# A change to a kernel

A Trainium2 kernel in raw Bass. Each change is traced through the code before it is run; then its result is given, and at the end why.

## The inputs

From the reference program:

~~~python
D_MODEL = 1024
BATCH = 1
SEQ = 512
DEPTH = 2
DEC_BATCH = 1
DEC_SEQ = 32
PAST_LEN = 256
CHUNK = 64
D_MIX = D_MODEL
D_POOL = D_MIX // 4
POOL_WINDOWS = (2, 4, 8, 16)
POOL_GROUP = D_POOL // len(POOL_WINDOWS)
POOL_HIST = max(POOL_WINDOWS) - 1
D_CONF = (D_MIX - D_POOL) // 2
CONF_WIDTH = 31
D_SC = D_MIX - D_POOL - D_CONF
SC_WIDTH = 3
D_IN = D_POOL + 2 * D_CONF + 3 * D_SC
PEER_HEADS = 8
PEER_NKEYS = 128
PEER_EXPERTS = PEER_NKEYS * PEER_NKEYS
PEER_TOPK = 16
PEER_DKEY = 128
PEER_DHALF = PEER_DKEY // 2
PEER_BLOCK = 128
EPS = 1e-6
kernel_name = 'hybrid_pool_conformer_shortconv_peer_step'
_drawn_inputs = setup_inputs
def setup_inputs(seed: int = 0) -> dict:
    key = jax.random.key(seed)
    ks = jax.random.split(key, 24)
    def nrm(k, shape, scale):
        return jax.random.normal(k, shape, jnp.float32) * scale
    return {
        'x_prompt': nrm(ks[0], (BATCH, SEQ, D_MODEL), 1.0),
        'x_sample': nrm(ks[1], (DEC_BATCH, DEC_SEQ, D_MODEL), 1.0),
        'state_pool': nrm(ks[2], (DEPTH, DEC_BATCH, POOL_HIST, D_POOL), 1.0),
        'state_dwconv': nrm(ks[3], (DEPTH, DEC_BATCH, CONF_WIDTH - 1, D_CONF), 0.5),
        'state_shortconv': nrm(ks[4], (DEPTH, DEC_BATCH, SC_WIDTH - 1, D_SC), 1.0),
        'g_mix': 1.0 + nrm(ks[5], (DEPTH, D_MODEL), 0.02),
        'w_in': nrm(ks[6], (DEPTH, D_MODEL, D_IN), D_MODEL ** -0.5),
        'w_pool': nrm(ks[7], (DEPTH, len(POOL_WINDOWS), POOL_GROUP, POOL_GROUP), POOL_GROUP ** -0.5),
        'pool_scale': 1.0 + nrm(ks[8], (DEPTH, D_POOL), 0.02),
        'w_dw': nrm(ks[9], (DEPTH, CONF_WIDTH, D_CONF), CONF_WIDTH ** -0.5),
        'b_dw': nrm(ks[10], (DEPTH, D_CONF), 0.02),
        'ln_g': 1.0 + nrm(ks[11], (DEPTH, D_CONF), 0.02),
        'ln_b': nrm(ks[12], (DEPTH, D_CONF), 0.02),
        'w_sc': nrm(ks[13], (DEPTH, SC_WIDTH, D_SC), SC_WIDTH ** -0.5),
        'w_out': nrm(ks[14], (DEPTH, D_MIX, D_MODEL), D_MIX ** -0.5),
        'g_ffn': 1.0 + nrm(ks[15], (DEPTH, D_MODEL), 0.02),
        'w_q': nrm(ks[16], (DEPTH, D_MODEL, PEER_HEADS * PEER_DKEY), D_MODEL ** -0.5),
        'sub_keys': nrm(ks[17], (DEPTH, PEER_HEADS, 2, PEER_NKEYS, PEER_DHALF), PEER_DHALF ** -0.5),
        'expert_u': nrm(ks[18], (DEPTH, PEER_EXPERTS, D_MODEL), D_MODEL ** -0.5),
        'expert_v': nrm(ks[19], (DEPTH, PEER_EXPERTS, D_MODEL), PEER_HEADS ** -0.5),
        'g_final': 1.0 + nrm(ks[20], (D_MODEL,), 0.02),
    }
def setup_inputs(seed=0):
    import zlib
    import numpy as np
    out = dict(_drawn_inputs(seed))
    spreads = {}
    factors = {'ln_b': 2.804, 'g_final': 2.953}
    for name, (base, spread) in spreads.items():
        noise = np.random.default_rng([zlib.crc32(name.encode()), seed]).standard_normal(out[name].shape)
        drawn = base * np.exp(spread * noise) if base else spread * noise
        out[name] = __import__('jax').numpy.asarray(drawn.astype(out[name].dtype))
    for name, factor in factors.items():
        out[name] = (out[name] * factor).astype(out[name].dtype)
    return out
~~~

## The kernel

This version passes the check below. Parts that the changes do not touch are left out, as marked.

~~~python
import math
from contextlib import ExitStack
import concourse.bass as bass
from concourse import mybir
ALU = mybir.AluOpType
ACT = mybir.ActivationFunctionType
AX = mybir.AxisListType
F32 = mybir.dt.float32
U32 = mybir.dt.uint32
I32 = mybir.dt.int32
P = 128
RING = 13
GROUP = 8
TICKS = 42
EPS = 1e-6
LOWEST = -3.0e38
NORM, NORM_ROWS, TURN_X, HT_SET, PROJ_A, PROJ_B, GATE_SIGMOID, HISTORY, GLU = 0, 1, 2, 3, 4, 6, 6, 6, 7
CONV, PROJ_C, POOLING, SH_COPY, POOL_MIX, POOL_KEEP, SHORT, MEAN, CENTRE = 8, 8, 9, 9, 10, 11, 12, 12, 13
OUT_A, OUT_B, SQUARE, VAR, SCALE, SILU, REPEAT, OUT_C, STATES, X1 = 13, 14, 14, 15, 16, 17, 18, 18, 19, 19
STD2, NORM2, TURN_X1, HT2_SET, QUERY, SCORES, ROUTE, FINISH, LOAD_X = 20, 21, 22, 23, 24, 26, 27, 39, 24
# ... lines 21 to 40 left out
def build(nc, A, O):
    DEPTH, D = A["g_mix"].shape
    SEQ, LS = A["x_prompt"].shape[1], A["x_sample"].shape[1]
    DP, DC, DSC = A["state_pool"].shape[3], A["state_dwconv"].shape[3], A["state_shortconv"].shape[3]
    HP, HC, HS = A["state_pool"].shape[2], A["state_dwconv"].shape[2], A["state_shortconv"].shape[2]
    NE = A["expert_u"].shape[1]
    HEADS, NK, DH = A["sub_keys"].shape[1], A["sub_keys"].shape[3], A["sub_keys"].shape[4]
    TOPK = 16
    KPICK = HEADS * TOPK
    DC8 = D // P
    CP, CC, CS = DP // P, DC // P, DSC // P
    D_IN = DP + 2 * DC + 3 * DSC
    WINDOWS = (2, 4, 8, 16)
    TILES = SEQ // P + 1
    ITEMS = len(ORDER)
    COPIES = P // LS
    SPICK = KPICK // COPIES
# ... lines 58 to 69 left out
        return COPIES if is_sample(m) else 1
    def outputs_state(m):
        return ORDER[m][1] >= TILES - 2
    def state_count(m):
# ... lines 74 to 79 stand in the diff
        if not t0 <= tick < t1:
            return range(0)
        whole = sum(weight[t0:t1])
        return range(*(lo + math.floor((hi - lo) * sum(weight[t0:t]) / whole + 1e-9) for t in (tick, tick + 1)))
# ... lines 84 to 90 left out
        both = [((i + 0.5) / len(part), p, key) for p, part in enumerate((some, others)) for i, key in enumerate(part)]
        return [key for _, _, key in sorted(both)]
    FETCHES = [key for n in range(ITEMS + 1) for tick in range(TICKS) for key in merged(u_at(n, tick), v_at(n, tick))]
    AT = {key: i for i, key in enumerate(FETCHES)}
    assert len(AT) == sum(picks(v) + width(v) for v in range(ITEMS))
    def landed(engine, key):
        engine.wait_ge(s_row[AT[key] % RING], 16 * (AT[key] // RING + 1))
# ... lines 98 to 105 left out
    GROUPS = [(v, g) for v in range(ITEMS) for g in range(width(v) // GROUP)]
    def groups_at(n, tick):
        after = v_at(n, tick + 1) if tick + 1 < TICKS else v_at(n + 1, 0)
# ... lines 109 to 125 left out
    with ExitStack() as ctx:
# ... lines 127 to 130 left out
        def sem(name):
            return ctx.enter_context(nc.semaphore(name))
        w_in = sb("w_in_sb", [P, DC8, D_IN])
        w_out = sb("w_out_sb", [P, DC8, D])
        w_q = sb("w_q_sb", [P, DC8, D])
        keys = sb("keys", [P, HEADS, NK])
        rows = sb("rows", [P, RING, D])
        xb = sb("x_mix", [P, D])
        x_out = sb("x_out", [P, D])
        hT = sb("hT", [P, DC8, P])
# ... lines 141 to 143 left out
        zbuf = sb("zbuf", [P, CC, HC + P])
        ubuf = sb("ubuf", [P, CP, HP + P])
# ... lines 146 to 155 left out
        ident = sb("ident", [P, P])
# ... lines 157 to 160 left out
        chan = sb("chan", [P, DEPTH, CC, HC + 1 + 3 + HS + 1])
        gain = sb("gain", [P, DEPTH, 2 * DC8 + CP])
# ... lines 163 to 167 left out
        keys_1 = nc.dram_tensor("keys_1", [P, HEADS * NK], F32).ap()
        NCH = HC + 1 + 3 + HS + 1
        TAP, BIAS, LNG, LNB, STAP = 0, HC + 1, HC + 2, HC + 3, HC + 4
        upper = work[:, 0:1024]
        zc = work[:, 0:384].rearrange("p (c t) -> p c t", c=CC)
        sig = work[:, 384:768].rearrange("p (c t) -> p c t", c=CC)
        lnstd = work[:, 384:512]
        win_a = work[:, 384:384 + CP * (HP + P)].rearrange("p (c t) -> p c t", c=CP)
        win_b = work[:, 672:672 + CP * (HP + P)].rearrange("p (c t) -> p c t", c=CP)
# ... lines 177 to 182 stand in the diff
        tv = work[:, 1024:1088].rearrange("p (h q k) -> p h q k", h=2, q=2)
        ti = work[:, 1088:1152].bitcast(U32).rearrange("p (h q k) -> p h q k", h=2, q=2)
        tif = work[:, 1152:1216].rearrange("p (h q k) -> p h q k", h=2, q=2)
# ... lines 186 to 190 left out
        psA, psB, psH, acc = ps("psA"), ps("psB"), ps("psH"), ps("acc")
        def tri(ap):
            return ap.rearrange("p (c t) -> p c t", t=P)
        p_u, p_val, p_gate = tri(psB[:, 0:256]), tri(psB[:, 256:640]), tri(psB[:, 640:1024])
        p_sh, p_sb = tri(psA[:, 0:384]), tri(psA[:, 384:768])
# ... lines 196 to 201 stand in the diff
        STATE_CHUNKS = [(ubuf, c, HP) for c in range(CP)] + [(zbuf, c, HC) for c in range(CC)] + \
# ... lines 203 to 209 stand in the diff
        s_wpz = sem("w_pool_cleared")
        s_wp = sem("w_pool_loaded")
        s_kld = sem("keys_loaded")
        s_ktT = sem("keys_turned")
        s_kset = sem("keys_set")
        s_k1 = sem("second_keys_copied")
        s_k1st = sem("second_keys_stored")
        s_k1ld = sem("second_keys_loaded")
        s_win = [sem(f"w_in_loaded_{j}") for j in range(4)]
        s_wout = sem("w_out_loaded")
        s_wq = sem("w_q_loaded")
        s_pA = sem("first_projection_made")
# ... lines 222 to 224 left out
        s_qry = sem("queries_made")
        s_sc2 = sem("last_scores_made")
# ... lines 227 to 234 left out
        s_hT = sem("hT_set")
        s_sig = sem("gate_sigmoid")
        s_z = sem("glu_set")
# ... lines 238 to 247 left out
        s_yp = sem("yT_pool_set")
        s_yb = sem("yT_conf_set")
        s_yc = sem("yT_short_set")
# ... lines 251 to 260 left out
        s_hT2 = sem("ffn_hT_set")
        s_h = sem("h_turned_back")
        s_qT = sem("queries_copied")
        s_sc = sem("first_scores_made")
# ... lines 265 to 282 left out
        dve_step = sem("dve_step")
# ... lines 284 to 288 left out
        def x_source(m):
# ... lines 290 to 293 left out
            return A["x_prompt"][0, m * P:(m + 1) * P, :]
        def x_loads(m):
            return 16 * sum(loads(i) for i in range(m + 1))
        def final_column(v):
            return 4 + 2 * (5, 6, 7, 8, 9).index(v)
        @block.sync
# ... lines 300 to 314 stand in the diff
                                 A["w_in"][l, 2 * j * P:(2 * j + 2) * P, :].rearrange("(c p) n -> p c n", p=P))\
                        .then_inc(s_win[j], 16)
            def load_w_out(l):
                sp.dma_start(w_out[:, :, :], A["w_out"][l].rearrange("(c p) n -> p c n", p=P)).then_inc(s_wout, 16)
            def load_w_q(l):
                sp.dma_start(w_q[:, :, :], A["w_q"][l].rearrange("(c p) n -> p c n", p=P)).then_inc(s_wq, 16)
            def load_keys():
                for l in range(DEPTH):
                    sp.dma_start(rows[:, 2 + l, :].rearrange("p (h q d) -> p h q d", h=HEADS, q=2),
                                 A["sub_keys"][l].rearrange("h q n d -> n h q d")).then_inc(s_kld, 16)
            def load_w_pool(l):
                sp.wait_ge(s_wpz, 1)
                for g in range(len(WINDOWS)):
                    r = 64 * (g % 2)
                    sp.dma_start(w_pool[r:r + 64, g // 2, r:r + 64], A["w_pool"][l, g]).then_inc(s_wp, 16)
# ... lines 330 to 338 left out
            def load_states(m):
                l = layer(m)
                sp.wait_ge(s_idsT, m)
                sp.dma_start(upper[0:HP, 0:DP], A["state_pool"][l, 0]).then_inc(s_hst, 16)
                sp.dma_start(upper[0:HC, DP:DP + DC], A["state_dwconv"][l, 0]).then_inc(s_hst, 16)
                sp.dma_start(upper[0:HS, DP + DC:D], A["state_shortconv"][l, 0]).then_inc(s_hst, 16)
            def store_states(m):
                l, o = layer(m), "sample" if is_sample(m) else "prompt"
                sp.wait_ge(s_nsc, state_count(m))
                sp.dma_start(O["new_pool_" + o][l, 0], upper[0:HP, 0:DP]).then_inc(s_nso, 16)
                sp.dma_start(O["new_dwconv_" + o][l, 0], upper[0:HC, DP:DP + DC]).then_inc(s_nso, 16)
                sp.dma_start(O["new_shortconv_" + o][l, 0], upper[0:HS, DP + DC:D]).then_inc(s_nso, 16)
# ... lines 351 to 359 stand in the diff
                    sp.wait_ge(s_x1, m + 1)
# ... lines 361 to 366 stand in the diff
                        sp.wait_ge(s_xost, 16 * i)
                    else:
                        sp.wait_ge(s_k1st, 16)
                    sp.wait_ge(s_xst, 16 * (v + 1))
                    sp.dma_start(x_out[0:width(v), :], x_mid[rows_of(v), :]).then_inc(s_xo, 16)
                for i, v in sums_at(n, tick):
                    if X_PLAN[i][0] == "sum":
                        sp.wait_ge(s_yend, v + 1)
                        sp.dma_start(x_mid[rows_of(v), :], x_out[0:width(v), :]).then_inc(s_xost, 16)
                for i, v in norms_at(n, tick):
                    sp.wait_ge(s_fin, NORMS.index(v) + 1)
                    k = ORDER[v][1]
                    dst = O["y_sample"][0] if is_sample(v) else O["y_prompt"][0, k * P:(k + 1) * P, :]
                    sp.dma_start(dst, x_out[0:width(v), :]).then_inc(s_xost, 16)
                if n == SWITCH:
                    before = sum(layer(m) == 0 for m in range(ITEMS))
                    if tick == SWITCH_W_IN:
                        sp.wait_ge(s_pC, before)
                        load_w_in(1)
                        sp.wait_ge(s_ya, before)
                        load_w_pool(1)
                    if tick == SWITCH_W_OUT:
# ... lines 389 to 395 stand in the diff
                        sp.dma_start(keys[:, :, :].rearrange("p h n -> p (h n)"), keys_1).then_inc(s_k1ld, 16)
                if (n, tick) == (ITEMS - 1, 1):
                    sp.wait_ge(s_xst, 16 * ITEMS)
                    sp.wait_ge(s_xn2, ITEMS)
                    sp.dma_start(xb[:, :], A["g_final"].rearrange("(a d) -> a d", a=1).partition_broadcast(P))\
# ... lines 401 to 407 stand in the diff
            load_w_q(0)
            for tick in range(TICKS):
                mixer(0, tick)
            for n in range(ITEMS + 2):
                for tick in range(TICKS):
# ... lines 413 to 419 left out
        def _(pool):
            nc.gpsimd.memset(w_pool[:, :, :], 0.0).then_inc(s_wpz, 1)
            nc.gpsimd.memset(ident[:, :], 0.0).then_inc(s_const, 1)
# ... lines 423 to 426 left out
            for at, (kind, m, i) in enumerate(FETCHES):
                j = at % RING
                if kind == "u":
                    if is_sample(m) and i == 0:
                        pool.wait_ge(s_ids, 4 * m + 4)
                    elif i % SPICK == 0:
                        pool.wait_ge(s_ids, 4 * m + i // SPICK + 1)
                    table, index = eu, ids[:, i:i + 1]
                else:
                    if i == 0:
# ... lines 437 to 442 stand in the diff
                                             in_offset=bass.IndirectOffsetOnAxis(ap=index, axis=0))\
                    .then_inc(s_row[j], 16)
        @block.scalar
        def _(act):
            steps = [0]
            def step(ins):
                ins.then_inc(act_step, 1)
                steps[0] += 1
            def settle():
                act.wait_ge(act_step, steps[0])
            def rms_std(src, junk, out, n, done):
                step(nc.scalar.activation(junk, src, ACT.Square, accum_out=stat[0:n, out:out + 1]))
                settle()
                nc.scalar.activation(stat[0:n, out + 1:out + 2], stat[0:n, out:out + 1], ACT.Sqrt,
                                     bias=eps[0:n, :], scale=1.0 / D).then_inc(done, 1)
            def norm_rows(m, col, inverted, done):
# ... lines 459 to 461 left out
                nc.scalar.activation(xn, xb[:, :], ACT.Copy, scale=stat[:, col + 1:col + 2]).then_inc(done, 1)
            def keep_keys():
                act.wait_ge(s_ktT, 1)
                nc.scalar.copy(keys[:, :, :].rearrange("p h n -> p (h n)"), acc[:, :]).then_inc(s_kset, 1)
                nc.scalar.copy(x_out[:, :], psH[:, :]).then_inc(s_k1, 1)
            def mixer(m, tick):
                l = layer(m)
# ... lines 469 to 477 stand in the diff
                    norm_rows(m, 0, s_inv1, s_xn)
                if tick == GATE_SIGMOID:
                    act.wait_ge(s_pA, m + 1)
                    nc.scalar.activation(sig[:, :, 0:L], p_gate[:, :, 0:L], ACT.Sigmoid).then_inc(s_sig, 1)
                if tick == SH_COPY:
                    act.wait_ge(s_pC, m + 1)
                    nc.scalar.copy(shc[:, :, 0:L], p_sh[:, :, 0:L]).then_inc(s_sh, 1)
                if tick == POOL_KEEP:
                    act.wait_ge(s_ya, m + 1)
                    for c in range(CP):
                        step(nc.scalar.activation(yT[:, c, 0:L], p_ya[:, c, 0:L], ACT.Copy,
                                                  scale=gain[:, l, 2 * DC8 + c:2 * DC8 + c + 1]))
# ... lines 490 to 497 stand in the diff
                    act.wait_ge(s_var, m + 1)
                    nc.scalar.activation(lnstd[:, 0:L], p_var[:, 0:L], ACT.Sqrt, bias=eps[:, :],
                                         scale=1.0 / DC).then_inc(s_lstd, 1)
                if tick == SILU:
                    act.wait_ge(s_xhat, m + 1)
                    for c in range(CC):
                        step(nc.scalar.activation(yT[:, CP + c, 0:L], zc[:, c, 0:L], ACT.Silu,
                                                  bias=chan[:, l, c, LNB:LNB + 1], scale=chan[:, l, c, LNG:LNG + 1]))
                    settle()
                    act.sem_inc(s_yb, 1)
                if tick == STD2:
                    act.wait_ge(s_x1, m + 1)
                    rms_std(xb[:, :], psA[:, :], 2, P, s_std2)
# ... lines 511 to 517 stand in the diff
                        nc.scalar.copy(qT[:, 4 * q:4 * q + 4, :], tri(psB[:, 512 * q:512 * q + 512]))\
                            .then_inc(s_qT, 1)
                if tick == FINISH:
                    act.wait_ge(s_e, m + 1)
# ... lines 522 to 526 left out
            def keep_coefficients(n):
                act.wait_ge(s_cturn, n + 1)
                nc.scalar.copy(coefT[:, n % 2, 0:width(n)], psH[:, 0:width(n)]).then_inc(s_cT, 1)
            def lay_out(v, g):
                k = GROUPS.index((v, g))
                act.wait_ge(s_cT, v + 1)
                if k >= 2:
                    u, before = GROUPS[k - 2]
                    done(act, ("v", u, GROUP * (before + 1) - 1))
                dst, src = laid[:, k % 2 * GROUP:(k % 2 + 1) * GROUP], coefT[:, v % 2, :]
                if is_sample(v):
                    src = src[:, g * GROUP:(g + 1) * GROUP]
                else:
                    dst = dst.rearrange("p (b a) -> p b a", a=4)
                    src = src.rearrange("p (a b) -> p b a", a=4)[:, g * GROUP // 4:(g + 1) * GROUP // 4, :]
                nc.scalar.copy(dst, src).then_inc(s_strip, 1)
            def final_std(i, v):
                n = width(v)
                if X_PLAN[i][0] == "both":
                    act.wait_ge(s_yend, v + 1)
# ... lines 547 to 555 stand in the diff
                        gelu_of(v)
                    for v in ended(n, tick, TURN):
                        keep_coefficients(v)
                    for i, v in norms_at(n, tick):
                        final_std(i, v)
                    if n + 1 < ITEMS:
                        mixer(n + 1, tick)
                    for v, g in groups_at(n, tick):
                        lay_out(v, g)
        @block.tensor
        def _(pe):
            def turn(out, in_, n=P):
# ... lines 568 to 585 stand in the diff
                last.then_inc(s_ktT, 1)
            def project_out(m, c, start, stop):
                pe.wait_ge(s_wout, 16 * (layer(m) + 1))
                for half in (0, 512):
                    last = nc.tensor.matmul(psA[:, half:half + 512], yT[:, c, :], w_out[:, c, half:half + 512],
                                            start=start, stop=stop)
                if stop:
                    last.then_inc(s_mix, 1)
            def project(m, dst, first, k):
                pe.wait_ge(s_win[k // 2], 16 * (layer(m) + 1))
                for c in range(DC8):
                    o = first + c * P
                    last = nc.tensor.matmul(dst[:, c * P:c * P + width(m)], w_in[:, k, o:o + P], hT[:, k, 0:width(m)],
                                            start=k == 0 and c % 4 == 0, stop=k == DC8 - 1, skip_group_check=True)
                return last
            def mixer(m, tick):
                l = layer(m)
                L = width(m)
                if tick == NORM:
                    if is_sample(m):
                        pe.wait_ge(s_hst, 48 * samples(m))
                        for i, (_, _, n) in enumerate(STATE_CHUNKS):
                            last = turn(psB[:, i * 32:i * 32 + n], upper[0:n, i * P:(i + 1) * P], n)
# ... lines 609 to 618 left out
                for first, dst, o, made in ((PROJ_A, psB, 0, s_pA), (PROJ_B, psA, D, s_pB)):
                    if tick in (first, first + 1):
                        for k in range(4 * (tick - first), 4 * (tick - first) + 4):
                            last = project(m, dst, o, k)
                            if k < DC8 - 1:
                                yield
                        if tick == first + 1:
                            last.then_inc(made, 1)
                if tick == PROJ_C:
                    pe.wait_ge(s_z, m + 1)
                    for k in range(DC8):
                        last = nc.tensor.matmul(p_sc2[:, 0, 0:L], w_in[:, k, 2 * D:D_IN], hT[:, k, 0:L],
                                                start=k == 0, stop=k == DC8 - 1)
                    last.then_inc(s_pC, 1)
                if tick == POOL_MIX:
                    pe.wait_ge(s_wp, 16 * (l + 1) * len(WINDOWS))
                    pe.wait_ge(s_pd, m + 1)
                    for c in range(CP):
                        last = nc.tensor.matmul(p_ya[:, c, 0:L], w_pool[:, c, :], pdif[:, c, 0:L],
# ... lines 638 to 645 stand in the diff
                        last = nc.tensor.matmul(p_mean[:, 0:L], ones[:, :], zc[:, c, 0:L],
                                                start=c == 0, stop=c == CC - 1)
                    last.then_inc(s_mean, 1)
                if tick == OUT_A:
                    pe.wait_ge(s_yc, m + 1)
                    project_out(m, 0, True, False)
# ... lines 652 to 657 left out
                if tick == VAR:
                    pe.wait_ge(s_sq, m + 1)
                    for c in range(CC):
                        last = nc.tensor.matmul(p_var[:, 0:L], ones[:, :], sig[:, c, 0:L],
                                                start=c == 0, stop=c == CC - 1)
                    last.then_inc(s_var, 1)
# ... lines 664 to 680 left out
                if tick == TURN_X1:
# ... lines 682 to 684 left out
                    for c in range(DC8):
                        last = turn(psB[:, c * P:(c + 1) * P], xn[:, c * P:(c + 1) * P])
                    last.then_inc(s_t2, 1)
                if tick in (QUERY, QUERY + 1):
                    if tick == QUERY:
                        pe.wait_ge(s_hT2, m + 1)
                        pe.wait_ge(s_wq, 16 * (l + 1))
                    for k in range(4 * (tick - QUERY), 4 * (tick - QUERY) + 4):
                        for h in range(HEADS):
                            last = nc.tensor.matmul(psB[:, h * P:(h + 1) * P], w_q[:, k, h * P:(h + 1) * P], hT[:, k, :],
                                                    start=k == 0 and h % 4 == 0, stop=k == DC8 - 1,
                                                    skip_group_check=True)
                        if k < DC8 - 1:
                            yield
                    if tick == QUERY + 1:
                        last.then_inc(s_qry, 1)
                if tick == SCORES:
                    if l == 0:
                        pe.wait_ge(s_kset, 1)
                    else:
# ... lines 705 to 711 stand in the diff
                                o = 512 * half + NK * (h % 4)
                                last = nc.tensor.matmul(dst[:, o:o + NK], qT[r, h, :], keys[r, h, :],
                                                        start=True, stop=True)
                        last.then_inc(made, 1)
                if tick == FINISH:
                    pe.wait_ge(s_idf, m + 1)
                    turn(psA[:, 0:L], idf[0:L, :], L).then_inc(s_iT, 1)
            def turn_h(n):
                if n:
                    pe.wait_ge(s_cT, n)
                pe.wait_ge(s_hT2, n + 1)
                for c in range(DC8):
                    last = turn(psH[:, c * P:(c + 1) * P], hT[:, c, :])
                last.then_inc(s_h, 1)
            def turn_coefficients(n):
                pe.wait_ge(s_coef, n + 1)
                if is_sample(n):
                    for q in range(COPIES):
                        r = slice(q * LS, (q + 1) * LS)
                        last = nc.tensor.matmul(psH[r, 0:LS], coef[r, 0:SPICK], ident[r, r], start=True, stop=True)
                else:
                    last = turn(psH[:, 0:P], coef[:, :])
                last.then_inc(s_cturn, 1)
            def add_tokens(some):
                for half in (0, 512):
                    for _, v, i in some:
                        at = AT["v", v, i]
# ... lines 739 to 746 left out
                        first = (k % 2 * GROUP + i % GROUP + 1) * LS - 1 - b
                        last = nc.tensor.matmul(acc[LS * a:LS * (a + 1), half:half + 512], strip[:, first:first + LS],
                                                rows[:, at % RING, half:half + 512], start=b == 0, stop=b == LS - 1,
# ... lines 750 to 762 stand in the diff
                        turn_coefficients(v)
                    if tick == TURN_H and n + 1 < ITEMS:
                        turn_h(n + 1)
                    tokens = v_at(n, tick)
                    some = 2 if u_at(n, tick) else 4
# ... lines 768 to 775 left out
        def _(dve):
            steps = [0]
            def step(ins):
                ins.then_inc(dve_step, 1)
                steps[0] += 1
            def settle(back=0):
                if steps[0] > back:
                    dve.wait_ge(dve_step, steps[0] - back)
# ... lines 784 to 786 left out
            def consts():
# ... lines 788 to 791 left out
                dve.sem_inc(s_ones, 1)
                dve.wait_ge(s_const, 3)
                chain(nc.vector.tensor_copy(iota_f[:, :], iota_i[:, :]))
                for g, w in enumerate(WINDOWS):
                    r = slice(64 * (g % 2), 64 * (g % 2) + 64)
                    step(nc.vector.tensor_scalar(rcnt[r, g // 2, :], iota_f[r, 0:TOPK], 1.0, float(w),
# ... lines 798 to 812 stand in the diff
                return nc.vector.tensor_tensor(
                    hT[:, :, :], ps_src[:, :].rearrange("p (c t) -> p c t", t=P),
# ... lines 815 to 827 stand in the diff
                        else:
                            step(nc.vector.scalar_tensor_tensor(out=zc[:, c, 0:L], in0=z, scalar=w,
                                                                in1=zc[:, c, 0:L], op0=ALU.mult, op1=ALU.add))
            def histories(m):
                for buf, h in ((zbuf, HC), (ubuf, HP), (mbuf, HS)):
                    if first_tile(m):
                        chain(nc.vector.memset(buf[:, :, 0:h], 0.0))
                    elif not is_sample(m):
                        chain(nc.vector.tensor_copy(buf[:, :, 0:h], buf[:, :, P:P + h]))
                yield
            def pool_windows(m):
                L = width(m)
# ... lines 840 to 891 left out
            def top16(some):
                back = len(some) - 1
                n = 512 // len(some)
                rest = [left[:, i * n:i * n + values.shape[-1]] for i, (values, _, _) in enumerate(some)]
                for values, out_v, _ in some:
                    step(nc.vector.max(out_v[:, 0:8], values))
                for values, out_v, out_i in some:
                    settle(back)
                    step(nc.vector.max_index(out_i[:, 0:8], out_v[:, 0:8], values))
                yield
                for (values, out_v, _), r in zip(some, rest):
                    step(nc.vector.match_replace(r, out_v[:, 0:8], values, LOWEST))
                yield
                for (_, out_v, _), r in zip(some, rest):
                    settle(back)
                    step(nc.vector.max(out_v[:, 8:16], r))
                for (_, out_v, out_i), r in zip(some, rest):
                    settle(back)
                    step(nc.vector.max_index(out_i[:, 8:16], out_v[:, 8:16], r))
                settle()
# ... lines 912 to 919 stand in the diff
                                  for o in (512 * half + NK * (2 * (pair % 2) + h),)])
                chain(nc.vector.tensor_copy(tif[:, :, :, :], ti[:, :, :, :]))
            def top_sums(m, pair):
                for h in range(2):
                    step(nc.vector.tensor_tensor(
                        cand[:, h, :, :], tv[:, h, 0, :].unsqueeze(2).to_broadcast([P, TOPK, TOPK]),
                        tv[:, h, 1, :].unsqueeze(1).to_broadcast([P, TOPK, TOPK]), ALU.add))
                settle()
                yield from top16([(cand[:, h, :, :].rearrange("p a b -> p (a b)"),
# ... lines 929 to 988 left out
            def mixer(m, tick):
                l, L = layer(m), width(m)
# ... lines 991 to 993 left out
                if tick == HT_SET:
                    if is_sample(m):
# ... lines 996 to 998 left out
                        step(nc.vector.tensor_copy(zbuf[:, :, 0:HC], ph[:, CP:CP + CC, 0:HC]))
                        step(nc.vector.tensor_copy(mbuf[:, :, 0:HS], ph[:, CP + CC:DC8, 0:HS]))
                        settle()
                        dve.sem_inc(s_hist, 1)
                        yield
# ... lines 1004 to 1012 stand in the diff
                    dve.sem_inc(s_z, 1)
                if tick == POOLING:
                    yield from pool_windows(m)
                    yield
# ... lines 1017 to 1022 stand in the diff
                    yield from short_conv(m)
                if tick == CENTRE:
                    dve.wait_ge(s_mean, m + 1)
                    nc.vector.scalar_tensor_tensor(
                        out=zc[:, :, 0:L], in0=p_mean[:, 0:L].unsqueeze(1).to_broadcast([P, CC, L]),
                        scalar=-1.0 / DC, in1=zc[:, :, 0:L], op0=ALU.mult, op1=ALU.add).then_inc(s_d, 1)
# ... lines 1029 to 1034 left out
                if tick == REPEAT and is_sample(m):
# ... lines 1036 to 1038 left out
                    dve.sem_inc(s_yr, 1)
# ... lines 1040 to 1069 left out
            def take_row(n, r):
# ... lines 1071 to 1074 left out
                nc.vector.tensor_tensor_reduce(rows[:, j, :], rows[:, j, :], psH[:, :], 1.0, 0.0,
                                               ALU.mult, ALU.add, dots[:, r:r + 1]).then_inc(s_free[j], 1)
            def take_sums(i, v):
# ... lines 1078 to 1080 left out
                nc.vector.tensor_tensor(x_out[0:n, :], acc[0:n, :], x_out[0:n, :], ALU.add).then_inc(s_yend, 1)
            def final_norm(v):
                n, col = width(v), final_column(v)
                dve.wait_ge(s_gfin, 16)
                dve.wait_ge(s_fstd, NORMS.index(v) + 1)
                chain(invert_std(col, n))
# ... lines 1087 to 1093 stand in the diff
                for tick in range(TICKS):
                    for i, v in sums_at(n, tick):
                        take_sums(i, v)
# ... lines 1097 to 1112 left out
def kernel(**inputs):
# ... lines 1114 to 1119 left out
    for name in _INS:
        a = _np.ascontiguousarray(inputs[name])
        arrays[f"in_{name}"] = a
        ins[name] = nc.dram_tensor(f"in_{name}", a.shape, _mybir.dt.from_np(a.dtype), kind="ExternalInput").ap()
# ... lines 1124 to 1126 left out
    for _ in range(2):
# ... lines 1128 to 1134 left out
~~~

## The check

Each version is built for the chip and then run in the instruction-level simulator with its race detector on. The run must end, and the outputs must be finite and agree with the reference within bounds. A version can fail by a data race, a semaphore race, a deadlock, NaN or inf, wrong values, a read of memory that it has not written, or a refusal by the build. The simulator fills memory that was never written with NaN and refuses most reads of bytes that still belong to an earlier tile.

## Change 1, to the kernel above

~~~diff
--- before.py
+++ after.py
@@ -74,6 +74,10 @@
         return sum(outputs_state(i) for i in range(m + 1))
     def samples(m):
         return sum(is_sample(i) for i in range(m + 1))
+    def queried(m):
+        return m + HEADS // 2
+    def copied(m, q):
+        return 2 * m + 3 + q
     def above(m):
         return ORDER.index((layer(m) - 1, ORDER[m][1]))
     def share(weight, t0, t1, lo, hi, tick):
@@ -177,6 +181,8 @@
         pdif = work[:, 960:1216].rearrange("p (c t) -> p c t", c=CP)
         shc = yT[:, CP + CC:DC8, :]
         qT = work[:, 0:1024].rearrange("p (h t) -> p h t", t=P)
+        prod = rows[:, 5:9, :].rearrange("p r d -> p (r d)")[:, 0:(HC + 1) * P].rearrange("p (k t) -> p k t", t=P)
+        qT0 = rows[:, RING - 1, :].rearrange("p (h t) -> p h t", t=P)
         cand = work[:, 0:512].rearrange("p (h a b) -> p h a b", h=2, a=TOPK)
         left = work[:, 512:1024]
         onehot = [work[:, o:o + 512].rearrange("p (h s m) -> p h s m", h=2, s=TOPK) for o in (0, 512)]
@@ -196,6 +202,7 @@
         p_sc01, p_sc2 = tri(psA[:, 768:1024]), tri(psB[:, 0:128])
         p_mean, p_var = psB[:, 768:896], psB[:, 896:1024]
         p_ya = tri(psB[:, 512:768])
+        p_u0, p_c2 = tri(acc[:, 0:256]), acc[:, 512:640]
         TAPS = HC // CONV_TICKS + 1
         def taps_of(tick):
             return range(TAPS * (tick - CONV), min(TAPS * (tick - CONV + 1), HC + 1))
@@ -203,7 +210,13 @@
                        [(mbuf, c, HS) for c in range(CS)]
         s_const = sem("consts_made")
         s_ones = sem("vector_consts_made")
-        s_prm = sem("params_loaded")
+        s_prm = sem("taps_loaded")
+        s_gn = sem("gains_loaded")
+        s_gnT = sem("gains_turned")
+        s_gnS = sem("gains_stored")
+        s_u0 = sem("first_u_made")
+        s_p2 = sem("first_tap_products_made")
+        s_c2 = sem("first_tap_sums_made")
         s_prmT = sem("params_turned")
         s_prmS = sem("params_stored")
         s_gfin = sem("g_final_loaded")
@@ -300,15 +313,16 @@
         def _(sp):
             def load_params():
                 for l in range(DEPTH):
+                    for name, r, n in (("g_mix", 0, DC8), ("g_ffn", DC8, DC8), ("pool_scale", 2 * DC8, CP)):
+                        sp.dma_start(rows[r:r + n, 1, l * P:(l + 1) * P],
+                                     A[name][l].rearrange("(c p) -> c p", p=P)).then_inc(s_gn, 16)
+                for l in range(DEPTH):
                     taps = rows[0:NCH, 0, l * DC:(l + 1) * DC]
                     sp.dma_start(taps[TAP:TAP + HC + 1, :], A["w_dw"][l]).then_inc(s_prm, 16)
                     sp.dma_start(taps[BIAS:BIAS + 1, :], A["b_dw"][l:l + 1, :]).then_inc(s_prm, 16)
                     sp.dma_start(taps[LNG:LNG + 1, :], A["ln_g"][l:l + 1, :]).then_inc(s_prm, 16)
                     sp.dma_start(taps[LNB:LNB + 1, :], A["ln_b"][l:l + 1, :]).then_inc(s_prm, 16)
                     sp.dma_start(taps[STAP:NCH, :], A["w_sc"][l]).then_inc(s_prm, 16)
-                    for name, r, n in (("g_mix", 0, DC8), ("g_ffn", DC8, DC8), ("pool_scale", 2 * DC8, CP)):
-                        sp.dma_start(rows[r:r + n, 1, l * P:(l + 1) * P],
-                                     A[name][l].rearrange("(c p) -> c p", p=P)).then_inc(s_prm, 16)
             def load_w_in(l):
                 for j in range(4):
                     sp.dma_start(w_in[:, 2 * j:2 * j + 2, :],
@@ -351,9 +365,6 @@
             def mixer(m, tick):
                 if tick == 0 and is_sample(m):
                     load_states(m)
-                if m == 0 and tick == SQUARE:
-                    sp.wait_ge(s_k1, 1)
-                    sp.dma_start(keys_1, x_out[:, :]).then_inc(s_k1st, 16)
                 if tick == STD2 and outputs_state(m):
                     store_states(m)
                 if tick == X1:
@@ -361,6 +372,9 @@
                     sp.dma_start(x_mid[rows_of(m), :], xb[0:width(m), :]).then_inc(s_xst, 16)
                 if tick == LOAD_X and m + 1 < ITEMS:
                     load_x(m + 1)
+                if tick == LOAD_X and m == 0:
+                    sp.wait_ge(s_k1, 1)
+                    sp.dma_start(keys_1, x_out[:, :]).then_inc(s_k1st, 16)
             def edges(n, tick):
                 for i, v in loads_at(n, tick):
                     if i:
@@ -389,7 +403,7 @@
                         sp.wait_ge(s_mix, before)
                         load_w_out(1)
                     if tick == SWITCH_W_Q:
-                        sp.wait_ge(s_qry, before)
+                        sp.wait_ge(s_qry, queried(before - 1))
                         load_w_q(1)
                         sp.wait_ge(s_sc2, before)
                         sp.wait_ge(s_k1st, 16)
@@ -401,7 +415,6 @@
                         .then_inc(s_gfin, 16)
             load_x(0)
             load_params()
-            load_w_in(0)
             load_keys()
             load_w_pool(0)
             load_w_out(0)
@@ -437,6 +450,8 @@
                         pool.wait_ge(s_idsT, m + 1)
                     a, b = place(m, i)
                     table, index = ev, idsT[:, m % 2, LS * a + b:LS * a + b + 1]
+                if at == RING - 1:
+                    pool.wait_ge(s_sc2, 1)
                 if at >= RING:
                     pool.wait_ge(s_free[j], at // RING)
                 nc.gpsimd.indirect_dma_start(out=rows[:, j, :], out_offset=None, in_=table[:, :],
@@ -469,9 +484,7 @@
                 L = width(m)
                 if tick == NORM:
                     act.wait_ge(s_x, x_loads(m))
-                    if m == 0:
-                        act.wait_ge(s_prmS, 2)
-                    else:
+                    if m:
                         act.wait_ge(s_idsT, m)
                     rms_std(xb[:, :], psA[:, :], 0, P, s_std1)
                 if tick == NORM_ROWS:
@@ -490,8 +503,6 @@
                     settle()
                     act.sem_inc(s_yp, 1)
                 if tick == SQUARE:
-                    if m == 0:
-                        keep_keys()
                     act.wait_ge(s_d, m + 1)
                     nc.scalar.activation(sig[:, :, 0:L], zc[:, :, 0:L], ACT.Square).then_inc(s_sq, 1)
                 if tick == VAR:
@@ -511,7 +522,7 @@
                 if tick == NORM2:
                     norm_rows(m, 2, s_inv2, s_xn2)
                 if tick == SCORES:
-                    act.wait_ge(s_qry, m + 1)
+                    act.wait_ge(s_qry, queried(m))
                     if outputs_state(m):
                         act.wait_ge(s_nso, 48 * state_count(m))
                     for q in range(2):
@@ -547,9 +558,31 @@
                 else:
                     act.wait_ge(s_xo, 16 * (i + 1))
                 rms_std(x_out[0:n, :], work[0:n, 0:D], final_column(v), n, s_fstd)
+            def first_products():
+                act.wait_ge(s_z, 1)
+                for k in range(HC + 1):
+                    step(nc.scalar.activation(prod[:, k, :], zbuf[:, CC - 1, k:k + P], ACT.Copy,
+                                              scale=chan[:, 0, CC - 1, k:k + 1]))
+                settle()
+                act.sem_inc(s_p2, 1)
+            def first_queries():
+                for pair in range(HEADS // 2):
+                    act.wait_ge(s_qry, pair + 1)
+                    nc.scalar.copy(qT0[:, 2 * pair:2 * pair + 2, :], tri(psB[:, 256 * pair:256 * pair + 256]))\
+                        .then_inc(s_qT, 1)
+            for j in range(4):
+                act.dma_start(w_in[:, 2 * j:2 * j + 2, :],
+                              A["w_in"][0, 2 * j * P:(2 * j + 2) * P, :].rearrange("(c p) n -> p c n", p=P))\
+                    .then_inc(s_win[j], 16)
             act.wait_ge(s_ones, 1)
-            for tick in range(TICKS):
+            for tick in range(SCORES):
                 mixer(0, tick)
+                if tick == GATE_SIGMOID:
+                    first_products()
+                if tick == NORM2:
+                    keep_keys()
+            first_queries()
+            mixer(0, FINISH)
             for n in range(ITEMS + 2):
                 for tick in range(TICKS):
                     for v in ended(n, tick, GELU):
@@ -568,18 +601,21 @@
                 return nc.tensor.transpose(out, in_, ident[0:n, 0:n])
             def params():
                 pe.wait_ge(s_const, 3)
-                pe.wait_ge(s_prm, 16 * 8 * DEPTH)
+                pe.wait_ge(s_gn, 16 * 3 * DEPTH)
+                for l in range(DEPTH):
+                    n = 2 * DC8 + CP
+                    last = turn(psH[:, l * 64:l * 64 + n], rows[0:n, 1, l * P:(l + 1) * P], n)
+                last.then_inc(s_gnT, 1)
+                pe.wait_ge(s_prm, 16 * 5 * DEPTH)
                 for l in range(DEPTH):
                     for c in range(CC):
                         o = (l * CC + c) * 64
-                        turn(acc[:, o:o + NCH], rows[0:NCH, 0, l * DC + c * P:l * DC + (c + 1) * P], NCH)
-                for l in range(DEPTH):
-                    n = 2 * DC8 + CP
-                    last = turn(psH[:, l * 64:l * 64 + n], rows[0:n, 1, l * P:(l + 1) * P], n)
+                        last = turn(acc[:, o:o + NCH], rows[0:NCH, 0, l * DC + c * P:l * DC + (c + 1) * P], NCH)
                 last.then_inc(s_prmT, 1)
             def turn_keys():
                 pe.wait_ge(s_kld, 16 * DEPTH)
-                pe.wait_ge(s_prmS, 2)
+                pe.wait_ge(s_gnS, 1)
+                pe.wait_ge(s_prmS, 1)
                 for l, dst in enumerate((acc, psH)):
                     for h in range(HEADS):
                         last = turn(dst[:, h * P:(h + 1) * P], rows[:, 2 + l, h * P:(h + 1) * P])
@@ -638,8 +674,6 @@
                                                 start=True, stop=True)
                     last.then_inc(s_ya, 1)
                 if tick == MEAN:
-                    if m == 0:
-                        turn_keys()
                     pe.wait_ge(s_yp, m + 1)
                     pe.wait_ge(s_zc, m + 1)
                     for c in range(CC):
@@ -705,7 +739,7 @@
                         pe.wait_ge(s_k1ld, 16)
                     for q, dst, made in ((0, psA, s_sc), (1, psB, s_sc2)):
                         yield
-                        pe.wait_ge(s_qT, 2 * m + 1 + q)
+                        pe.wait_ge(s_qT, copied(m, q))
                         for h in range(4 * q, 4 * q + 4):
                             for half in range(2):
                                 r = slice(half * DH, (half + 1) * DH)
@@ -750,13 +784,82 @@
                                                 skip_group_check=True)
                         if half:
                             last.then_inc(s_free[at % RING], 1)
+            def first_projection():
+                pe.wait_ge(s_hT, 1)
+                for k in range(DC8):
+                    pe.wait_ge(s_win[k // 2], 16)
+                    for c in range(CP, DC8):
+                        last = nc.tensor.matmul(psB[:, c * P:(c + 1) * P], w_in[:, k, c * P:(c + 1) * P], hT[:, k, :],
+                                                start=k == 0 and c in (CP, 4), stop=k == DC8 - 1,
+                                                skip_group_check=True)
+                last.then_inc(s_pA, 1)
+                pe.wait_ge(s_prmS, 1)
+                for k in range(DC8):
+                    for c in range(CP):
+                        last = nc.tensor.matmul(p_u0[:, c, :], w_in[:, k, c * P:(c + 1) * P], hT[:, k, :],
+                                                start=k == 0 and c == 0, stop=k == DC8 - 1, skip_group_check=True)
+                last.then_inc(s_u0, 1)
+            def first_conv():
+                pe.wait_ge(s_p2, 1)
+                for k in range(HC + 1):
+                    last = nc.tensor.matmul(p_c2, ident[:, :], prod[:, k, :], start=k == 0, stop=k == HC)
+                last.then_inc(s_c2, 1)
+            def first_queries():
+                pe.wait_ge(s_hT2, 1)
+                pe.wait_ge(s_wq, 16)
+                def queries(pair):
+                    for k in range(DC8):
+                        for h in (2 * pair, 2 * pair + 1):
+                            last = nc.tensor.matmul(psB[:, h * P:(h + 1) * P], w_q[:, k, h * P:(h + 1) * P], hT[:, k, :],
+                                                    start=k == 0 and h % 4 == 0, stop=k == DC8 - 1,
+                                                    skip_group_check=True)
+                    last.then_inc(s_qry, 1)
+                def scores(pair, dst):
+                    for h in (2 * pair, 2 * pair + 1):
+                        for half in range(2):
+                            r = slice(half * DH, (half + 1) * DH)
+                            o = 512 * half + NK * (h % 4)
+                            last = nc.tensor.matmul(dst[:, o:o + NK], qT0[r, h, :], keys[r, h, :], start=True, stop=True)
+                    return last
+                queries(0)
+                pe.wait_ge(s_kset, 1)
+                pe.wait_ge(s_qT, 1)
+                scores(0, psA).then_inc(s_sc, 1)
+                queries(1)
+                pe.wait_ge(s_qT, 2)
+                scores(1, psA).then_inc(s_sc, 1)
+                queries(2)
+                queries(3)
+                turn_h(0)
+                pe.wait_ge(s_qT, 4)
+                scores(2, psB)
+                scores(3, psB).then_inc(s_sc2, 1)
             params()
             pe.wait_ge(s_ones, 1)
-            for tick in range(TICKS):
-                if tick == ROUTE:
-                    turn_h(0)
+            for _ in mixer(0, TURN_X):
+                pass
+            first_projection()
+            for tick in (PROJ_B, PROJ_B + 1, PROJ_C):
                 for _ in mixer(0, tick):
                     pass
+            for _ in mixer(0, POOL_MIX):
+                pass
+            first_conv()
+            pe.wait_ge(s_yc, 1)
+            pe.wait_ge(s_yp, 1)
+            project_out(0, 0, True, False)
+            for _ in mixer(0, MEAN):
+                pass
+            project_out(0, 1, False, False)
+            for tick in (VAR, OUT_B, OUT_C):
+                for _ in mixer(0, tick):
+                    pass
+            turn_keys()
+            for _ in mixer(0, TURN_X1):
+                pass
+            first_queries()
+            for _ in mixer(0, FINISH):
+                pass
             for n in range(ITEMS + 1):
                 for tick in range(TICKS):
                     for v in ended(n, tick, TURN):
@@ -798,15 +901,19 @@
                                                  ALU.add, ALU.min))
                 settle()
                 chain(nc.vector.reciprocal(rcnt[:, :, :], rcnt[:, :, :]))
+            def gains():
+                dve.wait_ge(s_gnT, 1)
+                nc.vector.tensor_copy(
+                    gain[:, :, :],
+                    psH[:, 0:DEPTH * 64].rearrange("p (g r) -> p g r", r=64)[:, :, 0:2 * DC8 + CP])\
+                    .then_inc(s_gnS, 1)
+                dve.wait_ge(s_gnS, 1)
+            def channels():
                 dve.wait_ge(s_prmT, 1)
                 nc.vector.tensor_copy(
                     chan[:, :, :, :].rearrange("p l c r -> p (l c) r"),
                     acc[:, 0:DEPTH * CC * 64].rearrange("p (g r) -> p g r", r=64)[:, :, 0:NCH]).then_inc(s_prmS, 1)
-                nc.vector.tensor_copy(
-                    gain[:, :, :],
-                    psH[:, 0:DEPTH * 64].rearrange("p (g r) -> p g r", r=64)[:, :, 0:2 * DC8 + CP])\
-                    .then_inc(s_prmS, 1)
-                dve.wait_ge(s_prmS, 2)
+                dve.wait_ge(s_prmS, 1)
             def invert_std(col, n=P):
                 return nc.vector.reciprocal(stat[0:n, col + 1:col + 2], stat[0:n, col + 1:col + 2])
             def scale_turned(ps_src, l, first):
@@ -815,13 +922,14 @@
                     gain[:, l, first:first + DC8].unsqueeze(2).to_broadcast([P, DC8, P]), ALU.mult)
             def taps(m, some):
                 l, L = layer(m), width(m)
+                chunks = CC if m else CC - 1
                 for k in some:
                     if k % 3 == 2:
                         yield
-                    for c in range(CC):
+                    for c in range(chunks):
                         z = zbuf[:, c, k:k + L]
                         w = chan[:, l, c, k:k + 1]
-                        settle(CC - 1 if k else 0)
+                        settle(chunks - 1 if k else 0)
                         if k == 0:
                             step(nc.vector.tensor_scalar(zc[:, c, 0:L], z, w, chan[:, l, c, BIAS:BIAS + 1],
                                                          ALU.mult, ALU.add))
@@ -912,8 +1020,12 @@
             def top_keys(m, pair):
                 q = pair // 2
                 src = psB if q else psA
-                if pair == 0:
-                    dve.wait_ge(s_sc, m + 1)
+                if m == 0 and pair < 2:
+                    dve.wait_ge(s_sc, pair + 1)
+                elif m == 0:
+                    dve.wait_ge(s_sc2, 1)
+                elif pair == 0:
+                    dve.wait_ge(s_sc, m + 2)
                     dve.wait_ge(s_sc2, m + 1)
                 yield from top16([(src[:, o:o + NK], tv[:, h, half, :], ti[:, h, half, :])
                                   for h in range(2) for half in range(2)
@@ -1004,9 +1116,14 @@
                     dve.wait_ge(s_t1, m + 1)
                     scale_turned(psA, l, 0).then_inc(s_hT, 1)
                 if tick == HISTORY:
-                    yield from histories(m)
-                    dve.wait_ge(s_pA, m + 1)
-                    step(nc.vector.tensor_copy(ubuf[:, :, HP:HP + L], p_u[:, :, 0:L]))
+                    if m:
+                        yield from histories(m)
+                        dve.wait_ge(s_pA, m + 1)
+                    else:
+                        dve.wait_ge(s_u0, 1)
+                    step(nc.vector.tensor_copy(ubuf[:, :, HP:HP + L], (p_u if m else p_u0)[:, :, 0:L]))
+                    if m == 0:
+                        settle()
                 if tick == GLU:
                     dve.wait_ge(s_sig, m + 1)
                     chain(nc.vector.tensor_tensor(zbuf[:, :, HC:HC + L], p_val[:, :, 0:L], sig[:, :, 0:L], ALU.mult))
@@ -1017,6 +1134,10 @@
                 if CONV <= tick < CONV + CONV_TICKS:
                     yield from taps(m, taps_of(tick))
                     if tick == CONV + CONV_TICKS - 1:
+                        if m == 0:
+                            dve.wait_ge(s_c2, 1)
+                            step(nc.vector.tensor_scalar(zc[:, CC - 1, :], p_c2, chan[:, l, CC - 1, BIAS:BIAS + 1], None,
+                                                         ALU.add))
                         settle()
                         dve.sem_inc(s_zc, 1)
                 if tick == SHORT:
@@ -1087,7 +1208,17 @@
                 nc.vector.scalar_tensor_tensor(out=x_out[0:n, :], in0=x_out[0:n, :], scalar=stat[0:n, col + 1:col + 2],
                                                in1=xb[0:n, :], op0=ALU.mult, op1=ALU.mult).then_inc(s_fin, 1)
             consts()
-            for tick in range(TICKS):
+            gains()
+            for tick in (NORM_ROWS, HT_SET):
+                for _ in mixer(0, tick):
+                    pass
+            channels()
+            for _ in histories(0):
+                pass
+            for tick in (GLU, CONV, HISTORY, CONV + 1, CONV + 2, SHORT, CONV + 3):
+                for _ in mixer(0, tick):
+                    pass
+            for tick in range(CENTRE, TICKS):
                 for _ in mixer(0, tick):
                     pass
             for n in range(ITEMS + 2):
~~~

### Trace

1. Hunks in diff order.
- `queried`, `copied`: new semaphore targets for item 0's four query pairs.
- `prod` is in ring rows 5 to 8, `qT0` in ring row 12.
- `p_u0` is acc[0:256] (bank 0), `p_c2` is acc[512:640] (bank 1).
- New semaphores: `s_gn`, `s_gnT`, `s_gnS`, `s_u0`, `s_p2`, `s_c2`.
- SP: gain loads come first on `s_gn`; the `keys_1` store moves to LOAD_X; the `s_qry` target changes; `load_w_in(0)` leaves the queue.
- Pool: fetch 12 waits for `s_sc2`.
- ACT: w_in DMAs, `first_products`, late `keep_keys`, `first_queries`.
- PE: split `params`, late `turn_keys`, `first_projection`, `first_conv`, `first_queries`, and an explicit item 0 order.
- DVE: `gains`, `channels`, two tap chunks for item 0, `top_keys` waits, u read from acc, third chunk from `p_c2`, and an explicit tick order.

2. Parameters. Gain loads per layer are 3, so `s_gn` reaches 16*3*2 = 96. Tap loads per layer are 5, so `s_prm` reaches 160. Both waits ask for the full total. PE turns gains into psH and taps into acc[0:384]. DVE reads psH after `s_gnT` and acc after `s_prmT`. The first acc write by `p_u0` follows `pe.wait_ge(s_prmS, 1)`. The target of `s_prmS` fell from 2 to 1 along with its increments. `turn_keys` also waits for `s_gnS`.

3. Did ACT lose a needed order when `s_prmS` left NORM? ACT reads `chan` first in `first_products`, after `s_z`; DVE issues GLU only after `channels()` has waited for `s_prmS`. Its read of `gain` waits for `s_ya`, which needs `s_pd` from DVE. No unordered read remains there.

4. Space of `prod`: 31*128 = 3968 floats against 4*1024 = 4096. Its last slice k=30 reads zbuf 30:158, exactly HC+P. The zero history is written by `histories(0)` before GLU. Could a fetch land in rows 5 to 8 while PE reads them? Fetches wait for `s_ids`, produced by DVE after its `s_c2` wait, and `s_c2` is on the last product sum. Closed by `dve.wait_ge(s_c2, 1)`.

5. First projection. Chunks 2 and 3 lie in psB bank 0, 4 to 7 in bank 1. `start=k == 0 and c in (CP, 4)` clears each bank once, and the other chunks then overwrite cleared bits. Chunks 0 and 1 go to acc bank 0 with one start at c=0. `p_c2` has its own bank, so PE may write it while DVE reads `p_u0`. PROJ_C writes psB[0:128] after `s_z`, when DVE has read `p_val`; u is no longer there to be lost.

6. Wait cycle in item 0? DVE: GLU (`s_sig`), CONV, HISTORY (`s_u0`), CONV+1 with POOLING, CONV+2, SHORT, CONV+3 (`s_c2`). PE: `s_pA`, `s_u0`, `s_pB`, `s_pC`, POOL_MIX (`s_pd`), `s_c2`, then `s_yc` and `s_yp`. ACT: sigmoid, products, SH_COPY, POOL_KEEP, SQUARE. Each wait's producer precedes anything needing its result. The bodies of `pool_windows` and `short_conv` are left out, so their scratch use is not judged. No printed cycle appears.

7. Tap distance: with two chunks, `settle(1)` before chunk 0 leaves only the preceding chunk 1 step outstanding, so the earlier chunk 0 step is complete. The third chunk receives 31 products plus bias, equal to the old sum. Values hold.

8. Late keys: ACT order is `norm_rows(0, 2...)`, then `keep_keys`. PE reaches `turn_keys` after OUT_C, before TURN_X1, so `s_ktT` arrives. acc's `p_u0` and `p_c2` were consumed before `s_sq`, which VAR awaited. `scores(0, psA)` waits for `s_kset`. `turn_h(0)` overwrites psH after `s_qT` 2 or more; those ACT copies follow the psH copy in ACT's FIFO. The store to `keys_1` waits for `s_k1`. Nothing is lost.

9. Counts. `s_qry`: 4 after item 0, 5 after item 1; `queried(1)` = 5. `s_qT`: 4, then 5 and 6; `copied(1, 0)` = 5 and `copied(1, 1)` = 6. `s_sc`: 2, then 3 for item 1, matching `m + 2`. `s_sc2` stays m+1. Fetch 12 waits until the last score, the last read of `qT0`. All agree.

10. Accumulation bits in the pairwise queries. Pair 0 starts h=0, clearing psB bank 0. h=1, 2 and 3 find clear bits at k=0. Pair 2 does the same for bank 1 at h=4. Are values sound? Yes, since no other start hits the bank in between.

11. Who else touches those banks meanwhile? Pair 0: PE increments `s_qry` to 1, then waits for `s_qT` 1 before `queries(1)`; bank 0 is quiet. Pair 1: PE waits for `s_qT` 2 before `queries(2)`. Pair 2 differs. `queries(2)` writes psB[512:768] and raises `s_qry` to 3. The next line is `queries(3)`, which writes psB[768:1024], the same bank 1. On `act.wait_ge(s_qry, 3)` ACT runs `nc.scalar.copy(qT0[:, 4:6, :], tri(psB[:, 512:768]))`. The next PE wait on `s_qT` is `pe.wait_ge(s_qT, 4)`, after `queries(3)` and `turn_h(0)`. So 16 matmuls write bank 1 over all partitions while ACT reads it. Columns are disjoint, but the PSUM page of the Trainium skill says a TensorE write and a ScalarE read on one bank and quadrant raise a collision even at disjoint columns, with wrong data for the reader. Nothing orders the pair.

12. Same question for scores. `scores(0, psA)` fills columns 0:256 and 512:768, then `s_sc` is 1. DVE `top_keys(0, 0)` waits only for `pair + 1` = 1 and reads both psA banks. PE proceeds through `queries(1)` and `s_qT` 2 to `scores(1, psA)`, writing 256:512 and 768:1024, the same two banks. No PE wait names DVE. Formerly pair 0 waited for both score semaphores, so psA was finished. This is a second unordered bank sharing.

13. Remaining places: psB scores wait for `s_qT` 4, so ACT has left psB; DVE reads psB only after `s_sc2`. Operands of the new ACT, DVE and PE instructions sit in memories those engines may access, with fp32 writes.

14. Weighing: counts, bytes and values hold, and no deadlock shows. The forecast fault is the PSUM bank conflict between `queries(3)` and ACT's copy of pair 2, which start off the same completion and so meet practically always. The `scores(1, psA)` conflict with DVE's `top_keys` comes second in certainty though earlier in program order; it is the same kind of failure. The remaining chance of a pass lies in disjoint bytes being treated as no conflict.

Verdict before the run: it fails with a data race (chance of passing: 32 in 100).

### Result

The version failed with a data race.

~~~text
PsumBankConflict: PSUM bank conflict (core 0): PE WRITE(psA) and the earlier DVE READ(psA) both use PSUM bank 0, partitions 0-31, and nothing orders them: the earlier instruction is DVE instruction #124 and engine PE is only synchronized with DVE instructions through #113.
Prior Instruction I-16781 : DVE MatchReplace out=[dt.float32@work_set+768:[[1440, 128], [1, 128]]] in=[dt.float32@work_set+1056:[[1440, 128], [1, 8]], dt.float32@psA_set+128:[[1024, 128], [1, 128]]] imm_value=-3e+38  update:S[dve_step]++1
Current Instruction I-10212 :  PE Matmult wait:S[queries_copied]>=2 out=[dt.float32@psA_set+256:[[1024, 128], [1, 128]]] in=[dt.float32@keys_set+256:[[1024, 64], [1, 128]], dt.float32@rows_set+12544:[[13312, 64], [1, 128]]] start_tensor_calc=True stop_tensor_calc=True tile_size=(64, 128) tile_position=(0, 0) 
~~~

## Trying a fix

Step 12 found this: PE's write of psA_set+256, released by queries_copied 2, is `scores(1, psA)`; DVE #124 reads psA_set+128 for pair 0. PE knows DVE through #113 only. `acc` supplies separate banks without delaying pair 0; step 11's `queries(3)` needs `s_qT` 3.

~~~diff
--- before.py
+++ after.py
@@ -828,6 +828,7 @@
                 queries(1)
                 pe.wait_ge(s_qT, 2)
-                scores(1, psA).then_inc(s_sc, 1)
+                scores(1, acc).then_inc(s_sc, 1)
                 queries(2)
+                pe.wait_ge(s_qT, 3)
                 queries(3)
                 turn_h(0)
@@ -1020,5 +1021,5 @@
             def top_keys(m, pair):
                 q = pair // 2
-                src = psB if q else psA
+                src = acc if m == 0 and pair == 1 else psB if q else psA
                 if m == 0 and pair < 2:
                     dve.wait_ge(s_sc, pair + 1)
~~~

Pair 1's scores go to `acc`, whose keys ACT has copied before `s_kset`; DVE reads them there after `s_sc` 2. Token sums reach `acc` only through coefficients that need this routing. The added wait closes ACT's copy of pair 2 before `queries(3)`, and ACT's producer needs nothing later from PE. Counts stay. The risk is a left-out early use of `acc`, or a later fault that the stop hid; both seem less likely than a pass. Chance of passing: 80 in 100.

The patched version passed the check.

The run confirms the forecast; the patched version was not run on a chip. The patch cures the psA fault: pair 1 moves to `acc`, and DVE can still start on pair 0 after the first `s_sc`. `pe.wait_ge(s_qT, 3)` gives up the overlap of `queries(3)` with ACT's copy of pair 2. No run tested that wait alone. The forecast's order of token sums behind this routing rests partly on left-out lines.

## Why change 1 failed

The deciding rule is from the Trainium skill's PSUM page: a TensorE write and a VectorE read need ordering per bank and quadrant, whichever columns they touch.

In the kernel before the change, one `s_sc` increment followed all four heads, and pair 0 also waited for `s_sc2`, so psA was complete before DVE read.

On a chip, by that page, accesses that overlap in time raise `PSUM_COLLISION` and mostly give the reader wrong data. This was not run on a chip.

The trace in hindsight. Step 12 decided it: it names the reported pair, the banks and the missing PE wait.

Step 14 is false in its ranking: "The forecast fault is the PSUM bank conflict between `queries(3)` and ACT's copy". The run stopped earlier, at `scores(1, psA)` against DVE, which PE issues before `queries(2)`. Its doubt whether disjoint bytes escape the check is settled: they do not.

Step 11's fault is real in the printed code, but no run reported it, so step 14's claim that the two meet "practically always" was not shown. The patched version orders the pair with `pe.wait_ge(s_qT, 3)`.

Step 4's producer of `s_ids` is in left-out lines.

To carry over. When one semaphore for a finished PSUM tile is split into earlier partial increments, list for each increment what the producer writes next and check that each write either waits for the released reader or keeps off every bank and quadrant that reader is reading, disjoint columns notwithstanding.
